# A change to a kernel

A Trainium2 kernel in raw Bass for eight cores. Each change is traced through the code before it is run; then its result is given, and at the end why.

## The inputs

From the reference program:

~~~python
D_MODEL = 1024
BATCH = 2
SEQ = 8192
DEPTH = 1
HEAD_DIM = 64
GRID_W = 64
NA_HEADS = 8
NA_KH_MAX = 8
NA_KW = 16
NA_QCB = NA_KW
NA_SPAN = 2 * NA_KW
SW_HEADS = 8
SW_KV_HEADS = 2
SW_WINDOW = 128
SW_BLOCK = 128
T5_BUCKETS = 32
T5_MAX_DIST = 128
FFN_HIDDEN = -(-8 * D_MODEL // (3 * 256)) * 256
A_W = NA_HEADS * HEAD_DIM
B_QW = SW_HEADS * HEAD_DIM
B_KVW = SW_KV_HEADS * HEAD_DIM
IN_WIDTHS = [A_W, A_W, A_W, B_QW, B_KVW, B_KVW, D_MODEL, D_MODEL]
IN_WIDTH = sum(IN_WIDTHS)
IN_SPLITS = list(np.cumsum(IN_WIDTHS)[:-1])
RMS_EPS = 1e-6
NEG_INF = -1e30
def setup_inputs(seed: int = 0) -> dict:
    key = jax.random.key(seed)
    ks = jax.random.split(key, 18)
    f32 = jnp.float32
    def w(k, shape, fan_in):
        return jax.random.normal(k, shape, f32) * fan_in ** -0.5
    def gain(k, shape):
        return 1.0 + 0.05 * jax.random.normal(k, shape, f32)
    return {
        "x": jax.random.normal(ks[0], (BATCH, SEQ, D_MODEL), f32),
        "norm_mix": gain(ks[1], (DEPTH, D_MODEL)),
        "w_in": w(ks[2], (DEPTH, D_MODEL, IN_WIDTH), D_MODEL),
        "q_norm_a": gain(ks[3], (DEPTH, HEAD_DIM)),
        "k_norm_a": gain(ks[4], (DEPTH, HEAD_DIM)),
        "rpb_a": 0.1 * jax.random.normal(ks[5], (DEPTH, 2 * NA_KH_MAX - 1, 2 * NA_KW - 1, NA_HEADS), f32),
        "q_norm_b": gain(ks[6], (DEPTH, HEAD_DIM)),
        "k_norm_b": gain(ks[7], (DEPTH, HEAD_DIM)),
        "sink_b": 1.0 + 0.5 * jax.random.normal(ks[8], (DEPTH, SW_HEADS), f32),
        "t5_table": 0.1 * jax.random.normal(ks[9], (T5_BUCKETS, SW_HEADS), f32),
        "w_branch_a": w(ks[10], (DEPTH, A_W, D_MODEL), A_W),
        "w_branch_b": w(ks[11], (DEPTH, B_QW, D_MODEL), B_QW),
        "w_out": w(ks[12], (DEPTH, D_MODEL, D_MODEL), D_MODEL),
        "norm_ffn": gain(ks[13], (DEPTH, D_MODEL)),
        "w_gate": w(ks[14], (DEPTH, D_MODEL, FFN_HIDDEN), D_MODEL),
        "w_up": w(ks[15], (DEPTH, D_MODEL, FFN_HIDDEN), D_MODEL),
        "w_down": w(ks[16], (DEPTH, FFN_HIDDEN, D_MODEL), FFN_HIDDEN),
    }
~~~

## The kernel

This version passes the check below. Parts that the changes do not touch are left out, as marked.

~~~python
import numpy as np
import concourse.bass as bass
import concourse.mybir as mybir
from concourse.bass_utils import run_bass_kernel_spmd
F32 = mybir.dt.float32
BF16 = mybir.dt.bfloat16
AF = mybir.ActivationFunctionType
ALU = mybir.AluOpType
AX = mybir.AxisListType
NCORES = 8
D = 1024
T = 8192
TOK = 2048
NT = 16
NE = 20
FF = 2816
NFC = 22
NEG = -30000.0
EPS = 1e-6
HS = 4 * 20 * 16
MYBASE = 17920
SB_TOP = 229376
TOTAL = SB_TOP - MYBASE
_TILE_ORDER = np.arange(128).reshape(2, 8, 8).transpose(1, 0, 2).reshape(128)
def _t5_bucket(rel):
    half = 16
    max_exact = 8
    ret = (rel > 0).astype(np.int32) * half
    n = np.abs(rel)
    large = max_exact + (np.log(np.maximum(n, 1) / max_exact)
                         / np.log(128 / max_exact) * (half - max_exact)).astype(np.int32)
    large = np.minimum(large, half - 1)
    return ret + np.where(n < max_exact, n, large)
# ... lines 34 to 57 left out
def _build_tabB(t5):
    out = np.full((3, 128, 8, 128), NEG, dtype=np.float32)
    k = _TILE_ORDER[:, None]
    q = _TILE_ORDER[None, :]
    for jb in range(3):
        rel = (jb - 1) * 128 + k - q
        ok = np.abs(rel) <= 128
        vals = t5[_t5_bucket(rel), :]
        vals = np.where(ok[:, :, None], vals, np.float32(NEG))
        out[jb] = np.transpose(vals, (0, 2, 1))
    return np.ascontiguousarray(np.transpose(out, (1, 0, 2, 3)).reshape(128, 3 * 1024))
def build_program():
    nc = bass.Bass("TRN2", target_bir_lowering=False)
    PE, DVE, ACT, POOL, SP = nc.tensor, nc.vector, nc.scalar, nc.gpsimd, nc.sync
    def din(name, shape, dt=F32):
        return nc.dram_tensor(name, list(shape), dt, kind="ExternalInput").ap()
# ... lines 74 to 86 left out
    out = nc.dram_tensor("out", [TOK, D], F32, kind="ExternalOutput").ap()
    gts = nc.dram_tensor("gts", [4, 8, 128, 1024], BF16).ap()
    vscr = nc.dram_tensor("vscr", [10, 8, 2, 16, 520], BF16).ap()
    def at(name, shape, dt, rel):
        nbytes = int(np.prod(shape[1:])) * (4 if dt == F32 else 2)
        assert rel % 32 == 0, (name, rel)
        assert rel + nbytes <= TOTAL, (name, rel, nbytes, TOTAL)
        return nc.alloc_sbuf_tensor_at(name, list(shape), dt, offset=MYBASE + rel)
    QAT = at("QAT", [128, NT, 4, 128], BF16, 0)
    QBT = at("QBT", [128, NT, 4, 128], BF16, 16384)
    hT = at("hT", [128, 8, TOK], BF16, 32768)
    KBT = at("KBT", [128, 18 * 128], BF16, 65536)
    VB = at("VB", [128, 18, 2, 65], BF16, 70144)
    tabBsb = at("tabBsb", [128, 3, 1024], BF16, 74848)
    ZA = 80992
    tabAsb = at("tabAsb", [128, 6 * HS], BF16, ZA)
    KAT = at("KAT", [128, 4, NE * 128], BF16, ZA + 15360)
    Z1 = ZA + 35840
    CB = TOTAL - 5216
    gvec = at("gvec", [128, D], F32, CB)
    ident = at("ident", [128, 128], BF16, CB + 4096)
    SM = CB + 4096 + 256
# ... lines 109 to 128 left out
    NV = 5
    vst = [at("vst%d" % i, [128, 8, 65], BF16, Z1 + (51200 + 1056 * i if i < 3 else 33792 + 1056 * (i - 3)))
           for i in range(NV)]
    ZQ = Z1 + 54368
    Wsb["qA"] = at("WqA", [128, 8, 512], BF16, ZQ)
    Wsb["qB"] = at("WqB", [128, 8, 512], BF16, ZQ + 8192)
    ZS = ZQ + 16384
# ... lines 136 to 138 left out
    TAIL = ZS + 16384
# ... lines 140 to 143 left out
    VA = [at("VA%d" % i, [128, 10, 520], BF16, Z1 + 10400 * i) for i in range(2)]
    PT = [at("PT%d" % i, [128, 4, 320], BF16, Z1 + 20800 + 2560 * i) for i in range(6)]
    PR = [at("PR%d" % i, [128, 768], BF16, Z1 + 36160 + 1536 * i) for i in range(3)]
    ot = [at("ot%d" % i, [128, 256], BF16, Z1 + 40768 + 512 * i) for i in range(2)]
    ZG = Z1 + 42080
# ... lines 149 to 153 left out
    WY = [at("WY%d" % i, [128, 8, 128], BF16, wy_at[i]) for i in range(8)]
    ZB = ZA
# ... lines 156 to 158 left out
    ZO = ZB + 18432
    Wout = at("Wout", [128, 8, D], BF16, ZO)
    ZX = ZO + 16384
    xt2 = [at("xt2_%d" % i, [128, D], F32, ZX + 4096 * i) for i in range(4)]
    ZL = ZX + 16384
    gl = [at("gl%d" % i, [128, 1024], BF16, ZL + 2048 * i) for i in range(6)]
    ZF = ZL + 12288
# ... lines 166 to 173 left out
    WGU = [at("WGU%d" % j, [128, 2, 8, 128], BF16, gu_at[j]) for j in range(NFC)]
# ... lines 175 to 181 left out
    WD = [at("WD%d" % j, [128, D], BF16, d_at[j]) for j in range(NFC)]
    ps = nc.alloc_psum_tensor("ps", [128, 4096], F32)
    def bank(k, n=1):
        return ps[:, 512 * k:512 * (k + n)]
    def bankbf(k, n=1):
        return ps[:, 512 * k:512 * (k + n)].bitcast(BF16)
    def sem(name):
        return nc.alloc_semaphore(name)
# ... lines 190 to 195 left out
    s_stat, s_var, s_rsx, s_hs = sem("stat"), sem("var"), sem("rsx"), sem("hs")
    s_xtr, s_hT = sem("xtr"), sem("hT")
    s_vmm, s_vev, s_vone, s_scale = sem("vmm"), sem("vev"), sem("vone"), sem("scale")
    s_vst = [sem("vst%d" % i) for i in range(NV)]
    s_proj, s_vb, s_sq, s_red = sem("proj"), sem("vb"), sem("sq"), sem("red")
    s_rstd, s_qn, s_ttr, s_turn = sem("rstd"), sem("qn"), sem("ttr"), sem("turn")
    s_tab, s_zero = sem("tab"), sem("zero")
    s_qT = [sem("qT%d" % i) for i in range(4)]
# ... lines 204 to 206 left out
    s_wg = [sem("wg%d" % i) for i in range(4)]
    s_gmm, s_tanh, s_sig = sem("gmm"), sem("tanh"), sem("sig")
    s_gst = [sem("gst%d" % i) for i in range(3)]
    s_sB, s_expB, s_mulB, s_pvB = sem("sB"), sem("expB"), sem("mulB"), sem("pvB")
# ... lines 211 to 218 left out
    s_h2, s_h2tr, s_h2T = sem("h2"), sem("h2tr"), sem("h2T")
    s_wgu = [sem("wgu%d" % j) for j in range(11)]
    s_wd = [sem("wd%d" % j) for j in range(6)]
    s_gu, s_silu, s_u, s_dmm, s_fin = sem("gu"), sem("silu"), sem("u"), sem("dmm"), sem("fin")
    s_x2l = [sem("x2l%d" % i) for i in range(2)]
    s_ost = [sem("ost%d" % i) for i in range(2)]
    SPAN = [0, 8, 24, 32]
    CBS = (0, 3, 1, 2)
    VAR = [0, 1, 1, 2]
    NA, NB, NGATE = 80, 48, 64
    unitsA = [(hh, cb, kt) for cb in CBS for hh in range(2) for kt in range(10)]
    KAv = KAT[:].rearrange("p a (k b x c) -> p a k b x c", b=8, x=2, c=16)
    NXP = 7
    VONES = (0, 1, 5, 6, 18, 19)
    def hT_of(e):
        if 2 <= e <= 17:
            return hT, (e - 2) * 128
        return hTh, (e if e < 2 else e - 16) * 128
    def width(m):
        return 1024 if m >= NE else 640 if 1 <= m <= 18 else 512
    def proj_bank(m):
        return (2, 0, 6, 4)[(m - NE) % 4] if m >= NE else 4 if m == 19 else 2 * (m % 2)
    def quads(kt):
        return max(kt - 2, 0), min(kt, 7)
    def pv_unit(j):
        return 10 * (j // 4) + 3 + 2 * (j % 4)
    PV_AT = {n: [j for j in range(32) if pv_unit(j) + 2 == n] for n in range(NA + NB)}
    OT_AT = {n: [j for j in range(32) if pv_unit(j) + 4 == n] for n in range(NA + NB)}
    GMM_AT = {n: range(24 + 3 * n, 27 + 3 * n) for n in range(NA)}
    GMM_AT.update({NA + n: range(264 + 248 * n // NB, 264 + 248 * (n + 1) // NB) for n in range(NB)})
    GATE_AT = {n: [m // 8 for m in GMM_AT[n] if m % 8 == 7] for n in range(NA + NB)}
    LEAD = 5
    FRONT = {e: e + LEAD for e in range(10)}
    FRONT.update({11: 15, 13: 16, 15: 17, 17: 18, 19: 19})
    def gate_bank(g):
        return 2 + g if g < 2 else 6 + g % 2
    NG = 8
    STEPS = [("Y", 0, c) for c in range(8)] + [("Y", 1, 0), ("Y", 1, 1)]
    for x in range(22):
        STEPS += [("X", x // 2, x % 2), ("Y", (10 + x) // 8, (10 + x) % 8)]
    STEPS += [("X", 11, 0), ("X", 11, 1)]
    for j in range(NG):
        STEPS += [("G", 0, j), ("X", 12 + j // 2, j % 2)]
    X2_AT = {STEPS.index(("X", t, 1)) + 6: t + 4 for t in range(NT - 4)}
    H2_AT = {STEPS.index(("X", t, 1)) + 2: t for t in range(NT)}
    TR_AT = {STEPS.index(("X", t, 1)) + 5: t for t in range(NT)}
    AFTER = {u: ([(0, j) for j in range(NG, NFC)] if u == 0 else [(u, j) for j in range(NFC)]) for u in range(4)}
    def pe_program():
        def x_turn(e):
            if e == 0:
                PE.wait_ge(s_ident, 1)
            PE.wait_ge(s_hs, e + 1)
            if e > 0:
                PE.wait_ge(s_hT, e)
            pT = bankbf(4)
            for c in range(8):
                ins = PE.transpose(out=pT[:, c * 128:(c + 1) * 128], in_=hb[e % 4][:, c * 128:(c + 1) * 128],
                                   identity=ident[:])
            ins.then_inc(s_xtr, 1)
        def project(e, group, pb):
            src, c0 = hT_of(e)
            for c in range(8):
                if e == 0 and group == "vA" and c == 4:
                    PE.wait_ge(s_vA2, 16)
                ins = PE.matmul(pb, lhsT=src[:, c, c0:c0 + 128], rhs=Wsb[group][:, c, :], start=(c == 0), stop=(c == 7))
            return ins
        def v_group(e):
            PE.wait_ge(s_hT, e + 1)
            if e == 0:
                PE.wait_ge(s_w["vA"], 16)
            if e >= 2:
                PE.wait_ge(s_vev, e - 1)
            project(e, "vA", bank(6 + e % 2)).then_inc(s_vmm, 1)
        def k_group(e):
            bk = proj_bank(e)
            if e == 0:
                PE.wait_ge(s_w["kA"], 16)
            if e == 19:
                PE.wait_ge(s_hT, NE)
            elif e >= 2:
                PE.wait_ge(s_qn, e - 1)
            ins = project(e, "kA", bank(bk))
            if width(e) == 640:
                if e == 1:
                    PE.wait_ge(s_w["kvB"], 16)
                ins = project(e, "kvB", bank(bk + 1)[:, 0:256])
            ins.then_inc(s_proj, 1)
        def turn(m):
            pT = bankbf(5)
            PE.wait_ge(s_qn, m + 1)
            if m > 0:
                PE.wait_ge(s_turn, m)
            for c in range(width(m) // 128):
                ins = PE.transpose(out=pT[:, c * 128:(c + 1) * 128], in_=qn[m % 3][:, c * 128:(c + 1) * 128],
                                   identity=ident[:])
            ins.then_inc(s_ttr, 1)
        def q_group(tt):
            bk = proj_bank(NE + tt)
            if tt == 0:
                PE.wait_ge(s_hT, NE)
                PE.wait_ge(s_qn, 18)
                PE.wait_ge(s_w["qA"], 32)
            elif tt == 1:
                PE.wait_ge(s_qn, 19)
            elif tt == 2:
                PE.wait_ge(s_vev, NE)
            elif tt == 3:
                PE.wait_ge(s_qn, 20)
                PE.wait_ge(s_turn, 20)
            else:
                PE.wait_ge(s_qn, NE + tt - 3)
            project(tt + 2, "qA", bank(bk))
            if tt == 0:
                PE.wait_ge(s_w["qB"], 32)
            project(tt + 2, "qB", bank(bk + 1)).then_inc(s_proj, 1)
        def scores_A(n):
            hh, cb, kt = unitsA[n]
            q0, q1 = quads(kt)
            nq = 64 * (q1 - q0 + 1)
            b0 = 2 * (n % 2)
            if n == 0:
                PE.wait_ge(s_qn, 34)
            elif n == 1:
                PE.wait_ge(s_tanh, 2)
            else:
                PE.wait_ge(s_expA, n - 1)
            if n < 8:
# ... lines 346 to 350 left out
                    hp = 64 * par
                    k0 = kt * 256 + 4 * SPAN[cb]
                    ins = PE.matmul(bank(b0 + par)[:, pl * nq:(pl + 1) * nq],
                                    lhsT=KAT[hp:hp + 64, p, k0:k0 + 128],
                                    rhs=QAT[hp:hp + 64, 2 * q0:2 * q1 + 2, p, 32 * cb:32 * cb + 32],
                                    start=True, stop=True)
            ins.then_inc(s_sA, 1)
        def values_A(j):
            n = pv_unit(j)
            hh, cb, kt = unitsA[n]
            m, base, bk = j % 4, n - kt, 4 + j % 2
            if j < 2:
                PE.wait_ge(s_qn, 36)
                PE.wait_ge(s_zero, 1)
            else:
                PE.wait_ge(s_oA, j - 1)
            if j % 8 == 0:
                PE.wait_ge(s_va[(j // 8) % 2], 16 * (j // 16 + 1))
            for a, k in enumerate([2 * m + 1, 2 * m + 2, 2 * m, 2 * m + 3]):
                if k != 2 * m:
                    PE.wait_ge(s_mulA, base + k + 1)
                un = base + k
                c0 = {2 * m: 192, 2 * m + 1: 128, 2 * m + 2: 64, 2 * m + 3: 0}[k]
                for h in range(4):
                    hd = 4 * hh + 2 * (h % 2) + h // 2
                    ins = PE.matmul(bank(bk)[:, 65 * (hd % 4):65 * (hd % 4) + 65],
                                    lhsT=PT[un % 6][:, h, c0:c0 + 128],
                                    rhs=VA[(j // 8) % 2][:, k, hd * 65:hd * 65 + 65],
                                    start=(a == 0 and h == 0), stop=(a == 3 and h == 3))
            ins.then_inc(s_pvA, 1)
        def turn_A(j):
            pT = bankbf(4 + j % 2)[:, 528:784]
            PE.wait_ge(s_nA, j + 1)
            for c in range(2):
                ins = PE.transpose(out=pT[:, c * 128:(c + 1) * 128], in_=ot[j % 2][:, c * 128:(c + 1) * 128],
                                   identity=ident[:])
            ins.then_inc(s_otA, 1)
        def gate_product(m):
            g, c = m // 8, m % 8
            q, u = g // 4, g % 4
            if c == 0:
                if u == 0:
                    PE.wait_ge(s_wg[q % 4], 16 * (q // 4 + 1))
                if g < 4:
                    PE.wait_ge(s_qn, 35 if g >= 2 else 33)
                else:
                    PE.wait_ge(s_tanh, g - 1)
            ins = PE.matmul(bank(gate_bank(g)), lhsT=wgr[q % 4][:, c, :], rhs=hT[:, c, u * 512:(u + 1) * 512],
                            start=(c == 0), stop=(c == 7))
            if c == 7:
                ins.then_inc(s_gmm, 1)
        def gate(g):
            for m in range(8 * g, 8 * g + 8):
                gate_product(m)
        def scores_B(n):
            t, j = n // 3, n % 3
            b0 = 2 * (n % 2)
            if n < 2:
                PE.wait_ge(s_expA, 79 + n)
            else:
                PE.wait_ge(s_expB, n - 1)
            for g in range(2):
                ins = PE.matmul(bank(b0 + g), lhsT=KBT[g * 64:(g + 1) * 64, (t + j) * 128:(t + j + 1) * 128],
                                rhs=QBT[g * 64:(g + 1) * 64, t], start=True, stop=True)
            ins.then_inc(s_sB, 1)
        def values_B(t):
            if t == 0:
                PE.wait_ge(s_oA, 32)
                PE.wait_ge(s_vb, 18)
                PE.wait_ge(s_scale, 4)
            else:
                PE.wait_ge(s_oB, t)
            for j in range(3):
                n = 3 * t + j
                PE.wait_ge(s_mulB, n + 1)
                for h in range(8):
                    g = h // 4
                    ins = PE.matmul(bank(4 + g)[:, 65 * (h % 4):65 * (h % 4) + 65],
                                    lhsT=PTb[n % 6][:, h * 128:(h + 1) * 128], rhs=VB[:, t + j, g, :],
                                    start=(j == 0 and h % 4 == 0), stop=(j == 2 and h % 4 == 3))
            ins.then_inc(s_pvB, 1)
        def turn_B(t):
            PE.wait_ge(s_nB, t + 1)
            for r in range(4):
                pT = bankbf(4 + r // 2)[:, 528 + (r % 2) * 128:528 + (r % 2) * 128 + 128]
                ins = PE.transpose(out=pT, in_=otb[t % 2][:, r * 128:(r + 1) * 128], identity=ident[:])
            ins.then_inc(s_otB, 1)
        def branch(u, c):
# ... lines 439 to 441 left out
            if u == 0:
                PE.wait_ge(s_xwy[c], 32 if c < NXP else 16)
            if k < 2:
                PE.wait_ge(s_expB, 47)
            else:
                PE.wait_ge(s_t1, k - 1)
            for p in range(4):
# ... lines 449 to 451 left out
            if k < 2:
                PE.wait_ge(s_expB, 48)
            else:
                PE.wait_ge(s_t2, k - 1)
            for p in range(4):
# ... lines 457 to 459 left out
        def output(t, half):
            u, i = t // 4, t % 4
            if i == 0 and half == 0:
                PE.wait_ge(s_yadd, 8 * u + 8)
                if u == 0:
                    PE.wait_ge(s_wout, 16)
            x = 2 * t + half
            if x < 2:
                PE.wait_ge(s_tanh, 63 + x)
            else:
                PE.wait_ge(s_res, x - 1)
            for k in range(8):
# ... lines 472 to 474 left out
        def h2_turn(t):
            PE.wait_ge(s_h2, t + 1)
            if t < 2:
                PE.wait_ge(s_oB, 16)
            else:
                PE.wait_ge(s_h2T, t - 1)
            pT = bankbf(4 + t % 2)
            for c in range(8):
                ins = PE.transpose(out=pT[:, c * 128:(c + 1) * 128], in_=h2b[t % 2][:, c * 128:(c + 1) * 128],
                                   identity=ident[:])
            ins.then_inc(s_h2tr, 1)
        def gate_up(u, j):
            s, k = j % 2, NFC * u + j
            if k == 0:
                PE.wait_ge(s_t1, 32)
            elif k == 1:
                PE.wait_ge(s_t2, 32)
            else:
                PE.wait_ge(s_u, k - 1)
            if u == 0 and j % 2 == 0:
                PE.wait_ge(s_wgu[j // 2], 32)
            if j == 0:
# ... lines 497 to 510 left out
        x_turn(1)
        for e in range(1, LEAD):
            if e > 1:
                x_turn(e + 1)
            v_group(e)
            if e == 1:
                x_turn(2)
        for e in range(NE):
            if e in FRONT:
                if FRONT[e] + 1 < NE:
                    x_turn(FRONT[e] + 1)
                v_group(FRONT[e])
            if e >= 2:
                turn(e - 2)
            k_group(e)
        for tt in range(NT):
            q_group(tt)
            if tt < 2:
                turn(NE - 2 + tt)
        for g in range(3):
            gate(g)
        for n in range(NA):
            scores_A(n)
            for m in GMM_AT[n]:
                gate_product(m)
            for j in OT_AT[n]:
                turn_A(j)
            for j in PV_AT[n]:
                values_A(j)
        for n in range(NB):
            scores_B(n)
# ... lines 542 to 545 left out
            for j in PV_AT[NA + n]:
                values_A(j)
            if n % 3 == 0 and n >= 6:
                turn_B(n // 3 - 2)
            if n % 3 == 1 and n >= 4:
                values_B(n // 3 - 1)
        turn_B(14)
        for i, (kind, a, b) in enumerate(STEPS):
            if i in TR_AT:
                h2_turn(TR_AT[i])
            if kind == "Y":
                branch(a, b)
            elif kind == "X":
                output(a, b)
            else:
                gate_up(a, b)
            if i == 0:
# ... lines 563 to 565 left out
        for u in range(4):
            for _, j in AFTER[u]:
                gate_up(u, j)
                if u == 0 and j == NG + 2:
                    h2_turn(14)
                    h2_turn(15)
            for i in range(4):
                tile = 4 * u + i
                d0 = 4 + 2 * (i % 2)
                if tile == 0:
                    PE.wait_ge(s_h2T, 16)
                elif tile == 1:
                    PE.wait_ge(s_res, 32)
                else:
                    PE.wait_ge(s_fin, tile - 1)
                for c in range(2):
                    for j in range(NFC):
                        if i == 0 and c == 0:
                            PE.wait_ge(s_u, NFC * u + j + 1)
                        if tile == 0 and c == 0 and j % 4 == 0:
                            PE.wait_ge(s_wd[j // 4], 16 * min(4, NFC - j))
                        ins = PE.matmul(bank(d0 + c), lhsT=uT[j][:, i * 128:(i + 1) * 128],
                                        rhs=WD[j][:, c * 512:(c + 1) * 512], start=(j == 0), stop=(j == NFC - 1))
                ins.then_inc(s_dmm, 1)
    def dve_program():
        def h_scale(e):
            DVE.wait_ge(s_rsx, e + 1)
            if e == 0:
                DVE.wait_ge(s_scale, 2)
            DVE.scalar_tensor_tensor(out=hb[e % 4][:], in0=xt[e % 8][:], scalar=rsx[:, e:e + 1], in1=gvec[:],
                                     op0=ALU.mult, op1=ALU.mult).then_inc(s_hs, 1)
        def h_copy(e):
            dst, c0 = hT_of(e)
            DVE.wait_ge(s_xtr, e + 1)
            DVE.tensor_copy(out=dst[:, :, c0:c0 + 128],
                            in_=bankbf(4).rearrange("p (a t) -> p a t", a=8)).then_inc(s_hT, 1)
        def reduce(m):
            nh = width(m) // 64
            DVE.wait_ge(s_sq, m + 1)
            if m >= 3:
                DVE.wait_ge(s_rstd, m - 2)
            DVE.tensor_reduce(out=ssq[m % 3][:, 0:nh], in_=sq[m % 2][:, 0:nh, :], axis=AX.X,
                              op=ALU.add).then_inc(s_red, 1)
        def normalize(m):
            w, nh, s = width(m), width(m) // 64, m % 3
            DVE.wait_ge(s_rstd, m + 1)
            if width(m) == 640:
                DVE.wait_ge(s_vb, m)
# ... lines 614 to 619 left out
            DVE.tensor_tensor(
                out=(qq[m % 4] if m >= NE else qn[s])[:, 0:w].rearrange("p (h d) -> p h d", d=64),
                in0=bank(proj_bank(m), 2)[:, 0:w].rearrange("p (h d) -> p h d", d=64),
                in1=rstd[s][:, 0:nh].unsqueeze(2).to_broadcast([128, nh, 64]), op=ALU.mult).then_inc(s_qn, 1)
        def weigh_A(n):
            hh, cb, kt = unitsA[n]
# ... lines 626 to 636 left out
            if kt == 2:
                parts = [(12 * 16, 0, 64, 0), (64, 64, 128, 64)]
            elif kt == 7:
                parts = [(0, 0, 128, 0), (16 * 16, 128, 64, 128)]
            for t0, c0, w, s0 in parts:
# ... lines 642 to 644 left out
        def divide_A(j):
            i = j % 2
            ov = bank(4 + i)[:, 0:260].rearrange("p (h d) -> p h d", d=65)
            DVE.wait_ge(s_pvA, j + 1)
            DVE.reciprocal(out=rdenA[i][:].unsqueeze(2), in_=ov[:, :, 64:65]).then_inc(s_recA, 1)
            DVE.wait_ge(s_recA, j + 1)
            if j >= 2:
                DVE.wait_ge(s_otA, j - 1)
            DVE.tensor_tensor(out=ot[i][:].rearrange("p (h d) -> p h d", d=64), in0=ov[:, :, 0:64],
                              in1=rdenA[i][:].unsqueeze(2).to_broadcast([128, 4, 64]),
                              op=ALU.mult).then_inc(s_nA, 1)
        def weigh_B(n):
            t, j = n // 3, n % 3
            DVE.wait_ge(s_expB, n + 1)
            if n == 0:
                DVE.wait_ge(s_tab, 10)
            if n >= 6:
                DVE.wait_ge(s_pvB, n // 3 - 1)
            DVE.tensor_tensor(out=PTb[n % 6][:], in0=PRb[n % 2][:], in1=tabBsb[:, j, :],
                              op=ALU.mult).then_inc(s_mulB, 1)
# ... lines 665 to 680 left out
        def combine(k):
            DVE.wait_ge(s_ya, k + 1)
            DVE.wait_ge(s_gl[k % 6], 16 * (k // 6 + 1))
            if k == 0:
                for i in range(3):
                    DVE.wait_ge(s_gst[i], 16 * len(range(i, NGATE, 3)))
            if k >= 2:
                DVE.wait_ge(s_yadd, k - 1)
# ... lines 689 to 693 left out
        def residual(t, half):
            DVE.wait_ge(s_xmm, 2 * t + half + 1)
            if half == 0:
                DVE.wait_ge(s_xl2[t % 4], 16 * (t // 4 + 1))
            v = xt2[t % 4][:, half * 512:(half + 1) * 512]
            DVE.tensor_tensor(out=v, in0=bank(6 + half), in1=v, op=ALU.add).then_inc(s_res, 1)
        def h2_scale(t):
            DVE.wait_ge(s_rs2, t + 1)
            if t == 0:
                DVE.wait_ge(s_gv, 32)
            if t >= 2:
                DVE.wait_ge(s_h2tr, t - 1)
            DVE.scalar_tensor_tensor(out=h2b[t % 2][:], in0=xt2[t % 4][:], scalar=rs2[:, t:t + 1], in1=gvec[:],
                                     op0=ALU.mult, op1=ALU.mult).then_inc(s_h2, 1)
        def gated(u, j):
            s, k = j % 2, NFC * u + j
            DVE.wait_ge(s_silu, k + 1)
            if j == 0 and u > 0:
                DVE.wait_ge(s_dmm, 4 * u)
            DVE.tensor_tensor(out=uT[j][:], in0=bank(2 * s + 1), in1=sgb[s][:], op=ALU.mult).then_inc(s_u, 1)
# ... lines 714 to 740 left out
        for tt in range(NT):
            reduce(NE + tt)
            normalize(NE - 1 + tt)
            if tt == 2:
                DVE.wait_ge(s_proj, NE)
                for i in (3, 4):
                    DVE.wait_ge(s_vst[i], 16 * len(range(i, NE, NV)))
            if 2 <= tt < 8:
                DVE.memset(PT[tt - 2][:, :, 0:64], 0.0)
# ... lines 750 to 757 left out
        for n in range(NB):
            weigh_B(n)
            for j in PV_AT[NA + n]:
                divide_A(j)
            if n % 3 == 1 and n >= 4:
                divide_B(n // 3 - 1)
        for i, (kind, a, b) in enumerate(STEPS):
            if i in H2_AT:
                h2_scale(H2_AT[i])
            if kind == "Y":
                combine(8 * a + b)
            elif kind == "X":
                residual(a, b)
            else:
                gated(a, b)
            if i == 0:
                divide_B(15)
        for u in range(4):
            for _, j in AFTER[u]:
                gated(u, j)
                if u == 0 and j == NG:
                    h2_scale(15)
            for i in range(4):
# ... lines 781 to 785 left out
    def act_program():
        def x_square(e):
            if e < NXP:
                ACT.wait_ge(s_xwy[e], 16)
            else:
                ACT.wait_ge(s_xld[e % 8], 16 * ((e - NXP) // 8 + 1))
            if e >= 4:
                ACT.wait_ge(s_xtr, e - 3)
            ACT.activation(out=hb[e % 4][:], in_=xt[e % 8][:], func=AF.Square,
                           accum_out=ssqx[:, e:e + 1]).then_inc(s_stat, 1)
        def v_copy(e):
            i = e % NV
            ACT.wait_ge(s_vmm, e + 1)
            if e >= NV:
                ACT.wait_ge(s_vst[i], 16 * (e // NV))
            ACT.activation(out=vst[i][:, :, 0:64], in_=bank(6 + e % 2).rearrange("p (h d) -> p h d", d=64),
                           func=AF.Copy).then_inc(s_vev, 1)
        def square(m):
            w, nh = width(m), width(m) // 64
            ACT.wait_ge(s_proj, m + 1)
            if m == 0:
                ACT.wait_ge(s_ones, 2)
            if m >= 2:
                ACT.wait_ge(s_red, m - 1)
            ACT.activation(out=sq[m % 2][:, 0:nh, 0:64],
                           in_=bank(proj_bank(m), 2)[:, 0:w].rearrange("p (h d) -> p h d", d=64),
                           func=AF.Square).then_inc(s_sq, 1)
            if width(m) == 640:
                ACT.activation(out=VB[:, m - 1, :, 0:64],
                               in_=bank(proj_bank(m) + 1)[:, 128:256].rearrange("p (h d) -> p h d", d=64),
                               func=AF.Copy).then_inc(s_vb, 1)
        def turned(m):
            pT = bankbf(5)
            ACT.wait_ge(s_ttr, m + 1)
            if m == 0:
                ACT.wait_ge(s_scale, 3)
            ins = ACT.activation(out=KAv[:, :, m // 2, :, m % 2, :],
                                 in_=pT[:, 0:512].rearrange("p (a b c) -> p a b c", b=8, c=16),
                                 func=AF.Copy, scale=qsA[:, 0:1])
            if width(m) == 640:
                ins = ACT.activation(out=KBT[:, (m - 1) * 128:m * 128], in_=pT[:, 512:640],
                                     func=AF.Copy, scale=qsB[:, 0:1])
            ins.then_inc(s_turn, 1)
        def exp_A(n):
            q0, q1 = quads(unitsA[n][2])
            nq = 64 * (q1 - q0 + 1)
            ACT.wait_ge(s_sA, n + 1)
            if n >= 3:
                ACT.wait_ge(s_mulA, n - 2)
            ACT.activation(out=PR[n % 3][:, 0:4 * nq].rearrange("p (b x) -> p b x", b=2),
                           in_=bank(2 * (n % 2), 2).rearrange("p (b x) -> p b x", b=2)[:, :, 0:2 * nq],
                           func=AF.Exp).then_inc(s_expA, 1)
        def out_A(j):
            hh, cb, kt = unitsA[pv_unit(j)]
            m = j % 4
            ACT.wait_ge(s_otA, j + 1)
            ACT.activation(out=QAT[:, 4 * m:4 * m + 4, 2 * hh:2 * hh + 2, 32 * cb:32 * cb + 32].rearrange("p t a x -> p a t x"),
                           in_=bankbf(4 + j % 2)[:, 528:784].rearrange("p (a t x) -> p a t x", a=2, x=32),
                           func=AF.Copy).then_inc(s_oA, 1)
        def gate_tanh(g):
            ACT.wait_ge(s_gmm, g + 1)
            if g >= 3:
                ACT.wait_ge(s_sig, g - 2)
            ACT.activation(out=th[g % 3][:], in_=bank(gate_bank(g)), func=AF.Tanh, scale=0.5).then_inc(s_tanh, 1)
        def exp_B(n):
            b0 = 2 * (n % 2)
            ACT.wait_ge(s_sB, n + 1)
            if n >= 2:
                ACT.wait_ge(s_mulB, n - 1)
            ACT.activation(out=PRb[n % 2][:], in_=bank(b0, 2), func=AF.Exp).then_inc(s_expB, 1)
        def out_B(t):
            ACT.wait_ge(s_otB, t + 1)
            ACT.activation(
                out=QBT[:, t].rearrange("p (b i) q -> p b i q", b=2),
                in_=bankbf(4, 2).rearrange("p (b x) -> p b x", b=2)[:, :, 528:784].rearrange(
                    "p b (i q) -> p b i q", i=2),
                func=AF.Copy).then_inc(s_oB, 1)
        def x2_square(t):
            ACT.wait_ge(s_res, 2 * t + 2)
            if t == 0:
                ACT.wait_ge(s_pvB, 16)
            if t >= 2:
                ACT.wait_ge(s_h2tr, t - 1)
            ACT.activation(out=h2b[t % 2][:], in_=xt2[t % 4][:], func=AF.Square,
                           accum_out=ssq2[:, t:t + 1]).then_inc(s_sq2, 1)
        def h2_copy(t):
            ACT.wait_ge(s_h2tr, t + 1)
            ACT.activation(out=hT[:, :, t * 128:(t + 1) * 128],
                           in_=bankbf(4 + t % 2).rearrange("p (a t) -> p a t", a=8), func=AF.Copy).then_inc(s_h2T, 1)
        def table_step(k):
            if k == 0:
                ACT.wait_ge(s_cst, 16)
                ACT.activation(out=sinkexp[:], in_=cst[:, 4:12], func=AF.Exp).then_inc(s_tab, 1)
            elif k < 7:
                if k == 1:
                    ACT.wait_ge(s_tabA, 16)
                v = tabAsb[:, (k - 1) * HS:k * HS]
                ACT.activation(out=v, in_=v, func=AF.Exp).then_inc(s_tab, 1)
            else:
                if k == 7:
                    ACT.wait_ge(s_tabB, 16)
                v = tabBsb[:, k - 7, :]
                ACT.activation(out=v, in_=v, func=AF.Exp).then_inc(s_tab, 1)
        def silu(u, j):
            s, k = j % 2, NFC * u + j
            ACT.wait_ge(s_gu, k + 1)
            if k >= 2:
                ACT.wait_ge(s_u, k - 1)
            ACT.activation(out=sgb[s][:], in_=bank(2 * s), func=AF.Silu).then_inc(s_silu, 1)
        for e in range(4):
            x_square(e)
        for e in range(LEAD):
            v_copy(e)
            x_square(e + 4)
        for e in range(NE):
            if e in FRONT:
                v_copy(FRONT[e])
            if e >= 2:
                turned(e - 2)
            if e in FRONT and FRONT[e] + 4 < NE:
                x_square(FRONT[e] + 4)
            square(e)
        for tt in range(NT):
            square(NE + tt)
            if tt < 2:
                turned(NE - 2 + tt)
            if 1 <= tt <= 10:
                table_step(tt - 1)
        for g in range(3):
            gate_tanh(g)
        ACT.wait_ge(s_hT, NE)
        for i in range(NV):
            ACT.wait_ge(s_vst[i], 16 * len(range(i, NE, NV)))
        for n in range(NA):
            exp_A(n)
            for g in GATE_AT[n]:
                gate_tanh(g)
            for j in OT_AT[n]:
                out_A(j)
        ACT.wait_ge(s_mulA, NA)
        for n in range(NB):
# ... lines 927 to 929 left out
            for j in OT_AT[NA + n]:
                out_A(j)
            if n % 3 == 0 and n >= 6:
                out_B(n // 3 - 2)
        out_B(14)
        for i, (kind, a, b) in enumerate(STEPS):
            if i in TR_AT:
                h2_copy(TR_AT[i])
            if kind == "X" and b == 1:
                x2_square(a)
            elif kind == "G":
                silu(a, b)
            if i == 2:
                out_B(15)
        for u in range(4):
            for _, j in AFTER[u]:
                silu(u, j)
                if u == 0 and j == NG + 2:
                    h2_copy(14)
                    h2_copy(15)
    def pool_program():
        def load_w(k, part=0, parts=1):
            n = 8 // parts
            src = w_grp[k].rearrange("p (c n) -> p c n", c=8)
            POOL.dma_start(out=Wsb[k][:, part * n:(part + 1) * n, :], in_=src[:, part * n:(part + 1) * n, :]
                           ).then_inc(s_vA2 if k == "vA" and part == 1 else s_w[k], 16)
        def load_x(e):
            POOL.dma_start(out=xt[e][:], in_=xe[e * 128:(e + 1) * 128, :]).then_inc(s_xwy[e], 16)
        def x_rstd(e):
            POOL.wait_ge(s_stat, e + 1)
            POOL.tensor_scalar(out=rsx[:, e:e + 1], in0=ssqx[:, e:e + 1], scalar1=1.0 / D, scalar2=EPS,
                               op0=ALU.mult, op1=ALU.add).then_inc(s_var, 1)
            POOL.wait_ge(s_var, e + 1)
            POOL.tensor_tensor(out=rsx[:, e:e + 1], in0=rsx[:, e:e + 1], in1=mhalf[:, 0:1],
                               op=ALU.pow).then_inc(s_rsx, 1)
        def v_ones(e):
            if e >= NV:
                POOL.wait_ge(s_vst[e % NV], 16 * (e // NV))
            if e == 0:
                POOL.wait_ge(s_cst, 16)
                POOL.wait_ge(s_ones, 2 + NV)
            POOL.tensor_copy(out=vst[e % NV][:, :, 64:65],
                             in_=vms[:, e:e + 1].unsqueeze(1).to_broadcast([128, 8, 1])).then_inc(s_vone, 1)
        def rsqrt(m):
            nh, s = width(m) // 64, m % 3
            POOL.wait_ge(s_red, m + 1)
            if m >= 3:
                POOL.wait_ge(s_qn, m - 2)
            POOL.tensor_tensor(out=rstd[s][:, 0:nh], in0=ssq[s][:, 0:nh], in1=mhalf[:, 0:nh],
                               op=ALU.pow).then_inc(s_rstd, 1)
        def load_wg(q):
            if q >= 4:
                POOL.wait_ge(s_gmm, 4 * (q - 3))
            POOL.dma_start(out=wgr[q % 4][:].rearrange("p c n -> p (c n)"), in_=w_gt[q]).then_inc(s_wg[q % 4], 16)
        def gate_sig(g):
            q, u = g // 4, g % 4
            if u == 0 and q + 3 < 16:
                load_wg(q + 3)
            POOL.wait_ge(s_tanh, g + 1)
            if g >= 3:
                POOL.wait_ge(s_gst[g % 3], 16 * (g // 3))
            POOL.tensor_scalar(out=sg[g % 3][:], in0=th[g % 3][:], scalar1=0.5, scalar2=0.5,
                               op0=ALU.mult, op1=ALU.add).then_inc(s_sig, 1)
        def load_wy(k):
            POOL.dma_start(out=WY[k][:].rearrange("p c n -> p (c n)"), in_=w_y[k]).then_inc(s_xwy[k], 16)
        def load_gu(j):
            POOL.dma_start(out=WGU[j][:].rearrange("p a c n -> p (a c n)"), in_=w_gu[j]).then_inc(s_wgu[j // 2], 16)
        def load_wd(j):
            POOL.dma_start(out=WD[j][:], in_=w_dn[j]).then_inc(s_wd[j // 4], 16)
        def y_add(k):
            POOL.wait_ge(s_t2, k + 1)
            if k % 8 == 0 and k >= 16:
                POOL.wait_ge(s_xmm, k - 8)
            POOL.tensor_tensor(out=yT[(k // 8) % 2][:, k % 8, :], in0=t1s[k % 2][:], in1=t2s[k % 2][:],
                               op=ALU.add).then_inc(s_yadd, 1)
        def x2_rstd(t):
            POOL.wait_ge(s_sq2, t + 1)
            POOL.tensor_scalar(out=rs2[:, t:t + 1], in0=ssq2[:, t:t + 1], scalar1=1.0 / D, scalar2=EPS,
                               op0=ALU.mult, op1=ALU.add).then_inc(s_var2, 1)
            POOL.wait_ge(s_var2, t + 1)
            POOL.tensor_tensor(out=rs2[:, t:t + 1], in0=rs2[:, t:t + 1], in1=mhalf[:, 0:1],
                               op=ALU.pow).then_inc(s_rs2, 1)
        load_x(0)
        load_w("vA", 0, 2)
        load_x(1)
        load_w("vA", 1, 2)
        POOL.memset(identf[:], 0.0).then_inc(s_setp, 1)
        POOL.wait_ge(s_setp, 1)
        POOL.affine_select(out=identf[:], in_=identf[:], pattern=[[-1, 128]], compare_op=ALU.not_equal, fill=1.0,
                           base=0, channel_multiplier=1).then_inc(s_setp, 1)
        POOL.memset(mhalf[:], -0.5).then_inc(s_setp, 2)
        for e in range(2, 4):
            load_x(e)
        for i in range(2):
            POOL.memset(sq[i][:, :, 64:65], 64.0 * EPS).then_inc(s_ones, 1)
        for i in range(NV):
            POOL.memset(vst[i][:, :, 64:65], 1.0).then_inc(s_ones, 1)
        POOL.wait_ge(s_setp, 4)
        x_rstd(0)
        load_x(4)
        load_x(5)
        x_rstd(1)
        load_w("kA")
        load_x(6)
        load_w("kvB")
        x_rstd(2)
        x_rstd(3)
        for e in range(LEAD):
            if e in VONES:
                v_ones(e)
            x_rstd(e + 4)
        for e in range(NE):
            if e in FRONT:
                if FRONT[e] + 4 < NE:
                    x_rstd(FRONT[e] + 4)
                if FRONT[e] in VONES:
                    v_ones(FRONT[e])
            rsqrt(e)
            if 2 <= e < 10 and e % 2 == 0:
                load_w("qA" if e < 6 else "qB", (e // 2 - 1) % 2, 2)
            if e == 12:
                POOL.dma_start(out=tabAsb[:], in_=tabA).then_inc(s_tabA, 16)
                POOL.dma_start(out=tabBsb[:].rearrange("p a b -> p (a b)"), in_=tabB).then_inc(s_tabB, 16)
        POOL.wait_ge(s_proj, NE)
        for i in range(NV):
            POOL.wait_ge(s_vst[i], 16 * len(range(i, NE, NV)))
        for q in range(3):
            load_wg(q)
        for tt in range(NT):
# ... lines 1059 to 1061 left out
        for n in range(NA):
            for g in GATE_AT[n]:
                gate_sig(g)
            if n == 8:
                POOL.wait_ge(s_qn, 36)
                POOL.wait_ge(s_turn, NE)
            if n >= 8 and n % 4 == 0 and n < 40:
                load_wy((n - 8) // 4)
            if n in (48, 60):
                load_gu(0 if n == 48 else 1)
        for n in range(NB):
            for g in GATE_AT[NA + n]:
# ... lines 1074 to 1079 left out
        for i, (kind, a, b) in enumerate(STEPS):
            if kind == "Y":
                y_add(8 * a + b)
            elif kind == "X" and b == 1:
                x2_rstd(a)
            if i == 5:
# ... lines 1086 to 1089 left out
            for u, at_step in enumerate((13, 23, 39)):
                if i == at_step:
                    POOL.wait_ge(s_yb, 8 * u + 8)
                if i in (at_step, at_step + 2):
                    load_gu(9 + 2 * u + (i - at_step) // 2)
            if kind == "G" and b < 7:
                if b == 0:
                    POOL.wait_ge(s_yb, 32)
# ... lines 1098 to 1111 left out
    def sp_program():
        def x_load(e):
            SP.wait_ge(s_hs, e - 4)
            SP.dma_start(out=xt[e % 8][:], in_=xe[e * 128:(e + 1) * 128, :]).then_inc(s_xld[e % 8], 16)
        def v_store(e):
            SP.wait_ge(s_vev, e + 1)
            if e in VONES:
                SP.wait_ge(s_vone, VONES.index(e) + 1)
            SP.dma_start(out=vscr[e // 2, :, e % 2],
                         in_=vst[e % NV][:].rearrange("p h d -> p (h d)")).then_inc(s_vst[e % NV], 16)
        def q_transpose(tt):
            SP.wait_ge(s_qn, NE + tt + 1)
            for i, dst in enumerate((QAT, QBT)):
                SP.dma_start(out=dst[:, tt], in_=qq[tt % 4][:, 512 * i:512 * i + 512],
                             transpose=True).then_inc(s_qT[tt % 4], 16)
        def va_load(k):
            c0 = 4 * SPAN[CBS[k]]
            if k >= 2:
                SP.wait_ge(s_pvA, 8 * (k - 1))
            SP.dma_start(
                out=VA[k % 2][:], in_=vscr.rearrange("k b h c x -> k (b h c) x")[:, c0:c0 + 128].rearrange(
                    "k n x -> n k x")).then_inc(s_va[k % 2], 16)
        def gate_store(g):
            q, u = g // 4, g % 4
            SP.wait_ge(s_sig, g + 1)
            SP.dma_start(out=gts[u, q // 2][:, (q % 2) * 512:(q % 2) * 512 + 512],
                         in_=sg[g % 3][:]).then_inc(s_gst[g % 3], 16)
        def gate_load(k):
            u, c = k // 8, k % 8
            if k >= 6:
                SP.wait_ge(s_t2, k - 5)
            for g in (8 * c + u, 8 * c + 4 + u):
                SP.wait_ge(s_gst[g % 3], 16 * (g // 3 + 1))
            SP.dma_start(out=gl[k % 6][:], in_=gts[u, c]).then_inc(s_gl[k % 6], 16)
        def x2_load(t):
            if t >= 4:
                SP.wait_ge(s_st2[t % 4], 16 * (t // 4))
                SP.wait_ge(s_h2, t - 3)
            SP.dma_start(out=xt2[t % 4][:], in_=xe[(t + 2) * 128:(t + 3) * 128, :]).then_inc(s_xl2[t % 4], 16)
        def x2_store(t):
            SP.wait_ge(s_res, 2 * t + 2)
            SP.dma_start(out=out[t * 128:(t + 1) * 128, :], in_=xt2[t % 4][:]).then_inc(s_st2[t % 4], 16)
        def x2t_load(tile):
            if tile < 2:
                SP.wait_ge(s_st2[tile], 64)
                SP.wait_ge(s_h2, 16)
            else:
                SP.wait_ge(s_ost[tile % 2], 16 * (tile // 2))
            SP.dma_start(out=x2t[tile % 2][:], in_=out[tile * 128:(tile + 1) * 128, :]).then_inc(s_x2l[tile % 2], 16)
        SP.dma_start(out=grow[:], in_=gmix).then_inc(s_gv, 16)
        SP.dma_start(out=cst[:], in_=consts).then_inc(s_cst, 16)
        x_load(7)
        for e in range(LEAD):
            v_store(e)
            x_load(e + 8)
        for e in range(NE):
            if e in FRONT:
                v_store(FRONT[e])
                if FRONT[e] + 8 < NE:
                    x_load(FRONT[e] + 8)
        SP.wait_ge(s_proj, NE)
        for i in range(NV):
            SP.wait_ge(s_vst[i], 16 * len(range(i, NE, NV)))
        va_load(0)
        SP.wait_ge(s_hs, NE)
        for tt in range(NT):
# ... lines 1178 to 1192 left out
        for n in range(NB):
# ... lines 1194 to 1197 left out
            if n in (6, 10, 14, 18):
                x2_load((n - 6) // 4)
            if n >= 24 and n % 4 == 0:
                gate_load((n - 24) // 4)
        for i, (kind, a, b) in enumerate(STEPS):
            if kind == "Y":
                if 8 * a + b + 6 < 32:
                    gate_load(8 * a + b + 6)
            elif kind == "X" and b == 1:
                x2_store(a)
            if i in X2_AT:
# ... lines 1209 to 1218 left out
    PT_DONE = [max(j for j in range(32) if pv_unit(j) // 10 == n // 10 and pv_unit(j) - 3 <= n <= pv_unit(j)) + 1
# ... lines 1220 to 1226 left out
_CACHE = {}
def _host_inputs(x, norm_mix, w_in, q_norm_a, k_norm_a, rpb_a, q_norm_b, k_norm_b, sink_b, t5_table,
# ... lines 1229 to 1232 left out
    def cols(a, b):
        return f(wi[:, :, a:b].transpose(1, 0, 2)).reshape(128, -1)
# ... lines 1235 to 1254 left out
    for c in range(NCORES):
# ... lines 1256 to 1258 left out
        for i, a in enumerate((q_norm_a, k_norm_a, q_norm_b, k_norm_b)):
            consts[:, i] = np.tile(f(a[0]).reshape(64), 2)
# ... lines 1261 to 1287 left out
~~~

## The check

Each version is built for the chip and then run in the instruction-level simulator with its race detector on. The run must end, and the outputs must be finite and agree with the reference within bounds. A version can fail by a data race, a semaphore race, a deadlock, NaN or inf, wrong values, a read of memory that it has not written, or a refusal by the build. The simulator fills memory that was never written with NaN and refuses most reads of bytes that still belong to an earlier tile.

## Change 1, to the kernel above

~~~diff
--- before.py
+++ after.py
@@ -228,7 +228,7 @@
     NA, NB, NGATE = 80, 48, 64
     unitsA = [(hh, cb, kt) for cb in CBS for hh in range(2) for kt in range(10)]
     KAv = KAT[:].rearrange("p a (k b x c) -> p a k b x c", b=8, x=2, c=16)
-    NXP = 7
+    NXP = 8
     VONES = (0, 1, 5, 6, 18, 19)
     def hT_of(e):
         if 2 <= e <= 17:
@@ -237,7 +237,9 @@
     def width(m):
         return 1024 if m >= NE else 640 if 1 <= m <= 18 else 512
     def proj_bank(m):
-        return (2, 0, 6, 4)[(m - NE) % 4] if m >= NE else 4 if m == 19 else 2 * (m % 2)
+        return (2, 0, 4, 6)[(m - NE) % 4] if m >= NE else (0, 4, 2)[m % 3]
+    def value_bank(e):
+        return 5 + e % 2 if e < LEAD else 6
     def quads(kt):
         return max(kt - 2, 0), min(kt, 7)
     def pv_unit(j):
@@ -247,11 +249,15 @@
     GMM_AT = {n: range(24 + 3 * n, 27 + 3 * n) for n in range(NA)}
     GMM_AT.update({NA + n: range(264 + 248 * n // NB, 264 + 248 * (n + 1) // NB) for n in range(NB)})
     GATE_AT = {n: [m // 8 for m in GMM_AT[n] if m % 8 == 7] for n in range(NA + NB)}
-    LEAD = 5
-    FRONT = {e: e + LEAD for e in range(10)}
-    FRONT.update({11: 15, 13: 16, 15: 17, 17: 18, 19: 19})
+    LEAD = 7
+    FRONT = {}
+    for e in range(NE):
+        if (NE - LEAD) * (e + 1) // NE > len(FRONT):
+            FRONT[e] = LEAD + len(FRONT)
+    XSTEP = {FRONT[e] + 1: e for e in FRONT}
+    assert len(FRONT) == NE - LEAD and all(e <= FRONT[e] for e in FRONT)
     def gate_bank(g):
-        return 2 + g if g < 2 else 6 + g % 2
+        return 2 + g if g < 4 else 6 + g % 2
     NG = 8
     STEPS = [("Y", 0, c) for c in range(8)] + [("Y", 1, 0), ("Y", 1, 1)]
     for x in range(22):
@@ -270,7 +276,9 @@
             PE.wait_ge(s_hs, e + 1)
             if e > 0:
                 PE.wait_ge(s_hT, e)
-            pT = bankbf(4)
+            if XSTEP.get(e, 0) >= 4:
+                PE.wait_ge(s_turn, XSTEP[e] - 3)
+            pT = bankbf(7)
             for c in range(8):
                 ins = PE.transpose(out=pT[:, c * 128:(c + 1) * 128], in_=hb[e % 4][:, c * 128:(c + 1) * 128],
                                    identity=ident[:])
@@ -286,17 +294,19 @@
             PE.wait_ge(s_hT, e + 1)
             if e == 0:
                 PE.wait_ge(s_w["vA"], 16)
-            if e >= 2:
+            if e > LEAD:
+                PE.wait_ge(s_vev, e)
+            elif e >= 2:
                 PE.wait_ge(s_vev, e - 1)
-            project(e, "vA", bank(6 + e % 2)).then_inc(s_vmm, 1)
+            project(e, "vA", bank(value_bank(e))).then_inc(s_vmm, 1)
         def k_group(e):
             bk = proj_bank(e)
             if e == 0:
                 PE.wait_ge(s_w["kA"], 16)
-            if e == 19:
-                PE.wait_ge(s_hT, NE)
-            elif e >= 2:
-                PE.wait_ge(s_qn, e - 1)
+            if e == 1:
+                PE.wait_ge(s_vev, LEAD - 1)
+            elif e >= 3:
+                PE.wait_ge(s_qn, e - 2)
             ins = project(e, "kA", bank(bk))
             if width(e) == 640:
                 if e == 1:
@@ -304,8 +314,9 @@
                 ins = project(e, "kvB", bank(bk + 1)[:, 0:256])
             ins.then_inc(s_proj, 1)
         def turn(m):
-            pT = bankbf(5)
+            pT = bankbf(7)
             PE.wait_ge(s_qn, m + 1)
+            PE.wait_ge(s_hT, min(max(FRONT[e] for e in FRONT if e <= m + 3) + 2, NE))
             if m > 0:
                 PE.wait_ge(s_turn, m)
             for c in range(width(m) // 128):
@@ -321,9 +332,9 @@
             elif tt == 1:
                 PE.wait_ge(s_qn, 19)
             elif tt == 2:
+                PE.wait_ge(s_qn, 20)
+            elif tt == 3:
                 PE.wait_ge(s_vev, NE)
-            elif tt == 3:
-                PE.wait_ge(s_qn, 20)
                 PE.wait_ge(s_turn, 20)
             else:
                 PE.wait_ge(s_qn, NE + tt - 3)
@@ -360,7 +371,7 @@
             hh, cb, kt = unitsA[n]
             m, base, bk = j % 4, n - kt, 4 + j % 2
             if j < 2:
-                PE.wait_ge(s_qn, 36)
+                PE.wait_ge(s_tanh, 3 + j)
                 PE.wait_ge(s_zero, 1)
             else:
                 PE.wait_ge(s_oA, j - 1)
@@ -391,8 +402,8 @@
             if c == 0:
                 if u == 0:
                     PE.wait_ge(s_wg[q % 4], 16 * (q // 4 + 1))
-                if g < 4:
-                    PE.wait_ge(s_qn, 35 if g >= 2 else 33)
+                if g < 6:
+                    PE.wait_ge(s_qn, (33, 35, 36)[g // 2])
                 else:
                     PE.wait_ge(s_tanh, g - 1)
             ins = PE.matmul(bank(gate_bank(g)), lhsT=wgr[q % 4][:, c, :], rhs=hT[:, c, u * 512:(u + 1) * 512],
@@ -520,13 +531,13 @@
                 if FRONT[e] + 1 < NE:
                     x_turn(FRONT[e] + 1)
                 v_group(FRONT[e])
-            if e >= 2:
-                turn(e - 2)
+            if e >= 3:
+                turn(e - 3)
             k_group(e)
         for tt in range(NT):
             q_group(tt)
-            if tt < 2:
-                turn(NE - 2 + tt)
+            if tt < 3:
+                turn(NE - 3 + tt)
         for g in range(3):
             gate(g)
         for n in range(NA):
@@ -598,7 +609,7 @@
             dst, c0 = hT_of(e)
             DVE.wait_ge(s_xtr, e + 1)
             DVE.tensor_copy(out=dst[:, :, c0:c0 + 128],
-                            in_=bankbf(4).rearrange("p (a t) -> p a t", a=8)).then_inc(s_hT, 1)
+                            in_=bankbf(7).rearrange("p (a t) -> p a t", a=8)).then_inc(s_hT, 1)
         def reduce(m):
             nh = width(m) // 64
             DVE.wait_ge(s_sq, m + 1)
@@ -798,7 +809,7 @@
             ACT.wait_ge(s_vmm, e + 1)
             if e >= NV:
                 ACT.wait_ge(s_vst[i], 16 * (e // NV))
-            ACT.activation(out=vst[i][:, :, 0:64], in_=bank(6 + e % 2).rearrange("p (h d) -> p h d", d=64),
+            ACT.activation(out=vst[i][:, :, 0:64], in_=bank(value_bank(e)).rearrange("p (h d) -> p h d", d=64),
                            func=AF.Copy).then_inc(s_vev, 1)
         def square(m):
             w, nh = width(m), width(m) // 64
@@ -815,7 +826,7 @@
                                in_=bank(proj_bank(m) + 1)[:, 128:256].rearrange("p (h d) -> p h d", d=64),
                                func=AF.Copy).then_inc(s_vb, 1)
         def turned(m):
-            pT = bankbf(5)
+            pT = bankbf(7)
             ACT.wait_ge(s_ttr, m + 1)
             if m == 0:
                 ACT.wait_ge(s_scale, 3)
@@ -900,15 +911,15 @@
         for e in range(NE):
             if e in FRONT:
                 v_copy(FRONT[e])
-            if e >= 2:
-                turned(e - 2)
+            if e >= 3:
+                turned(e - 3)
             if e in FRONT and FRONT[e] + 4 < NE:
                 x_square(FRONT[e] + 4)
             square(e)
         for tt in range(NT):
             square(NE + tt)
-            if tt < 2:
-                turned(NE - 2 + tt)
+            if tt < 3:
+                turned(NE - 3 + tt)
             if 1 <= tt <= 10:
                 table_step(tt - 1)
         for g in range(3):
@@ -1029,10 +1040,11 @@
         load_x(4)
         load_x(5)
         x_rstd(1)
+        load_x(6)
         load_w("kA")
-        load_x(6)
+        x_rstd(2)
+        load_x(7)
         load_w("kvB")
-        x_rstd(2)
         x_rstd(3)
         for e in range(LEAD):
             if e in VONES:
@@ -1160,7 +1172,6 @@
             SP.dma_start(out=x2t[tile % 2][:], in_=out[tile * 128:(tile + 1) * 128, :]).then_inc(s_x2l[tile % 2], 16)
         SP.dma_start(out=grow[:], in_=gmix).then_inc(s_gv, 16)
         SP.dma_start(out=cst[:], in_=consts).then_inc(s_cst, 16)
-        x_load(7)
         for e in range(LEAD):
             v_store(e)
             x_load(e + 8)
~~~

### Trace

1. The hunks in order.
- `NXP` 7→8: tile 7 is loaded by Pool on `s_xwy[7]`.
- `proj_bank` for K becomes `(0, 4, 2)[m % 3]`, and q banks become 2, 0, 4, 6.
- New `value_bank`: 5/6 for `e < LEAD`, otherwise 6.
- `LEAD` 5→7, a computed `FRONT`, and `XSTEP`.
- `gate_bank`: 2..5 for the first four gates.
- `x_turn`, `turn`, `h_copy` and `turned` use bank 7, with new waits on `s_turn` and `s_hT`.
- `v_group`, `k_group` and `q_group` get new waits.
- `values_A` and `gate_product` get new waits.
- The K turns lag by three instead of two, on PE and ACT.
- Pool load order changes, and SP loses `x_load(7)`.

2. The new schedule by hand. `13*(e+1)//20` exceeds the length at e = 1, 3, 4, 6, 7, 9, 10, 12, 13, 15, 16, 18, 19. So `FRONT` is {1:7, 3:8, 4:9, 6:10, 7:11, 9:12, 10:13, 12:14, 13:15, 15:16, 16:17, 18:18, 19:19}. That is thirteen entries, each with e <= FRONT[e], so both asserts hold. `XSTEP` is {8:1, 9:3, 10:4, 11:6, ...}. PE's lead loop reaches `x_turn(7)` and `v_group(6)`. Then e=0 does only `k_group(0)`, and e=1 does `x_turn(8)`, `v_group(7)`, `k_group(1)`.

3. Does `NXP = 8` keep its counts? `x_square(7)` waits `s_xwy[7]` >= 16, raised by `load_x(7)`. For e=8 the wait is `16*((8-8)//8+1)` = 16 on `s_xld[0]`, raised by SP's `x_load(8)`; e=16 needs 32. `branch` asks 32 for `c < NXP`, so slot 7 now has two loads, x and WY. The removed `x_load(7)` also drops its wait for `s_hs` >= 3, but the first load of `xt[7]` has no printed earlier user. The counts agree.

4. Value banks. `5 + e % 2` gives e=0:5, 1:6, 2:5, 3:6, 4:5, 5:6, 6:5, and from 7 on bank 6. Does `v_group(7)` find bank 6 free? Its predecessor there is `v(5)`. Because 7 > LEAD is false, the wait is `s_vev` >= 6, meaning copies 0..5 are done. That is right. `v_group(8)` waits `s_vev` >= 8, so copy 7 is done, also right.

5. Bank 5 passes from values to projections. `k_group(1)` has `bk = 4`; its width is 640, so `project(e, "kvB", bank(bk + 1)[:, 0:256])` writes bank 5 on all partitions. The last value tile in bank 5 is e=6 (5 + 6%2). Its reader is `v_copy(6)`, with `in_=bank(value_bank(e))`, whose increment makes `s_vev` 7. The new line is `PE.wait_ge(s_vev, LEAD - 1)`, which is 6 and covers only copies 0..5. The question is whether another wait orders `v_copy(6)` before this matmul.

6. The PE waits between `v_group(6)` and that matmul, one at a time.
- `k_group(0)` waits only for `s_w["kA"]`.
- `x_turn(8)` waits `s_hs` >= 9 and `s_hT` >= 8. `XSTEP.get(8)` is 1, so there is no `s_turn` wait.
- `v_group(7)` waits `s_hT` >= 8 and `s_vev` >= 6.
- `k_group(1)` waits `s_vev` >= 6 and `s_w["kvB"]`.

ACT runs `v_copy(4)`, `x_square(8)`, `v_copy(5)`, `x_square(9)`, `v_copy(6)`, `x_square(10)`. `s_hs` 9 needs `rsx` 9, hence `x_square(8)`, two copies too early. Pool's `x_rstd(8)` sits at e=4 of its lead loop, before `v_ones(5)`, and adds nothing later.

`s_hT` 8 is `h_copy(7)`, which follows `x_turn(7)` and so needs nothing of `v_copy(6)` directly. The order of `h_scale` and `h_copy` in DVE's front is left out. Only an `h_scale(10)` placed ahead of `h_copy(7)` would bring in `x_square(10)`, and no printed line shows that.

7. The consequence. `v_copy(6)` also waits `s_vst[1]` >= 16 for the store of tile 1, so it can be late while PE goes on. PE then writes bank 5 with the kvB product while ScalarE reads it. The Trainium skill's PSUM page says a TensorE write and a ScalarE read on one bank and quadrant are not arbitrated and must be guarded by a semaphore. Even without overlap in time, the pair has no printed order, and columns 0:256 of value tile 6 could be replaced.

8. The K rotation for later trips. `k_group(3)` uses bank 0 and waits `s_qn` >= 1 (normalize 0). `k_group(4)` uses bank 4 and waits `s_qn` >= 2. `k_group(19)` uses bank 4 and waits `s_qn` >= 17, so normalize 16 is done. `normalize` itself waits `s_vb` for width 640, so the VB copy is covered. `k_group(2)` in banks 2 and 3 is a first use. These close.

9. Bank 7 is shared by x and K turns. `turn(0)` at e=3 waits `s_hT` >= 8+2 = 10, so `h_copy(9)` of `x_turn(9)` is done. `x_turn(10)` at step 4 waits `s_turn` >= 1, the copy of turn(0). `x_turn(19)` at step 18 waits `s_turn` >= 15, where the last turn issued is turn(14). `turn(17)` caps at `s_hT` 20. Each change of user has its wait. No cycle shows: ACT's `turned(0)` follows `v_copy(8)`, and PE issues `v_group(8)` before `turn(0)`.

10. Query banks. tt=0 in bank 2 waits `s_qn` 18 (17%3=2). tt=1 in bank 0 waits 19. tt=2 in bank 4 waits 20. tt=3 in banks 6 and 7 waits `s_vev` 20 and `s_turn` 20; `turn(19)` is issued after `q_group(2)`, before this wait. tt=4 waits `s_qn` 21 for bank 2. ACT's matching order is `square(22)`, then `turned(19)`. It ends.

11. Gates. The last queries are m=32 in bank 2, 33 in 0, 34 in 4, 35 in 6. Gates 0 and 1 wait `s_qn` 33, gates 2 and 3 wait 35, and gates 4 and 5 (banks 6, 7) wait 36. `values_A(0)` at n=5 uses bank 4 after `s_tanh` 3, and j=1 at n=7 uses bank 5 after 4. `scores_A(0)` waits 34 for bank 0. All hold.

12. Weighing. The later handovers carry matching counts. The bank 5 handover in step 5 is one count short: the wait says 6 where the last reader makes 7, and nothing printed supplies the missing order. A detector of unordered accesses would meet this early, before any output. The remaining doubt is DVE's unprinted front order. The forecast is a data race on PSUM bank 5 between `v_copy(6)` and the kvB product of `k_group(1)`.

Verdict before the run: it fails with a data race (chance of passing: 14 in 100).

### Result

The version failed with a data race.

~~~text
PsumBankConflict: PSUM bank conflict (core 0): PE WRITE(ps) and the earlier Activation READ(ps) both use PSUM bank 5, partitions 0-31, and nothing orders them: the earlier instruction is Activation instruction #17 and engine PE is only synchronized with Activation instructions through #15.
Prior Instruction I-8517 : ACT Activation out=[dt.bfloat16@vst1_84_set:[[520, 128], [65, 8], [1, 64]]] in=[dt.float32@ps_set+2560:[[4096, 128], [1, 512]], 0, 1, 0] func=ActivationFunctionType.Copy  update:S[vev]++1
Current Instruction I-429 :  PE Matmult out=[dt.float32@ps_set+2560:[[4096, 128], [1, 256]]] in=[dt.bfloat16@WkvB_67_set:[[2048, 128], [1, 256]], dt.bfloat16@hTh_78_set+128:[[4096, 128], [1, 128]]] start_tensor_calc=True stop_tensor_calc=False tile_size=(128, 128) tile_position=(0, 0) 
~~~

## Trying a fix

Step 5 found this fault. The read is v_copy(6), #17 by ACT's printed order, into vst1; the write is the kvB product of k_group(1) on bank 5. #15 is v_copy(5), which PE reaches through s_vev 6. With LEAD 7 the reader makes the count 7, so the wait must be for LEAD.

~~~diff
--- before.py
+++ after.py
@@ -305,5 +305,5 @@
                 PE.wait_ge(s_w["kA"], 16)
             if e == 1:
-                PE.wait_ge(s_vev, LEAD - 1)
+                PE.wait_ge(s_vev, LEAD)
             elif e >= 3:
                 PE.wait_ge(s_qn, e - 2)
~~~

At s_vev 7 the copy of value tile 6 is complete before k_group(1) writes bank 5. ACT needs only v_group(6) and the store of tile 1 for it, and both come ahead of the new wait, so no cycle arises. The other printed bank handovers recount correctly. The risk lies in left-out lines: DVE's front order against the new s_hT wait in turn, and reuse of memory around the later turn(19) or the earlier load of tile 7. Chance of passing: 79 in 100.

The patched version passed the check.

The pass confirms that `PE.wait_ge(s_vev, LEAD)` orders `v_copy(6)` before the kvB product, and that none of the risks named in the forecast failed this check. The patched version was not run on a chip. The patch cures the fault and gives up no part of the change, only the overlap of `k_group(1)`, its kA product in bank 4 included, with that copy. Placing the wait just before the kvB product would keep the kA product free.

## Why change 1 failed

The rule that decides the case is that two engines on one PSUM bank and quadrant need an ordering; it is in the message and on the Trainium skill's PSUM page. In the first kernel value tiles used banks 6 and 7, which no K projection touched, so `k_group(1)` needed no wait for a value copy.

A chip can be harmed: that page says such a pair is not arbitrated, raises `PSUM_COLLISION` and spoils the data read. Even without overlap, the product could replace columns of tile 6 first. Not run on a chip.

The trace in hindsight. The forecast was right. Steps 5 and 6 decided it, and they hold. Step 6 left open the unprinted order of `h_scale` and `h_copy`; the message settles it, since PE was synchronized only through #15. The pass of the patched version agrees with the closures of steps 3, 4 and 8 to 11 under this check. The trace named no second fault, and the run of the patched version showed none.

To carry over. When PSUM banks are reassigned so that one bank passes from one use to another, find the last tile in that bank under the new map and check that the new writer is ordered after that tile's reader, by a direct wait or through other semaphores. For a direct wait on a semaphore that the reader raises by one for every tile, in order from tile 0, the count is the tile's index plus one.
